# A change to a kernel

A Trainium2 kernel in Tile. Each change is traced through the code before it is run; then its result is given, and at the end why.

## The inputs

From the reference program:

~~~python
D_MODEL = 1024
BATCH = 1
SEQ = 256
DEPTH = 2
CTX_LEN = 256
GRID_W = 64
DA_HEADS = 6
DA_DIM = 32
DA_VDIM = 2 * DA_DIM
MLA_HEADS = 6
MLA_NOPE = 64
MLA_ROPE = 32
MLA_VDIM = 64
MLA_Q_RANK = 256
MLA_KV_RANK = 128
RET_HEADS = 4
RET_DIM = 64
RET_CHUNK = 128
DA_WIDTH = DA_HEADS * DA_VDIM
MLA_WIDTH = MLA_HEADS * MLA_VDIM
RET_WIDTH = RET_HEADS * RET_DIM
MIX_WIDTH = DA_WIDTH + MLA_WIDTH + RET_WIDTH
IN_SPLIT_SIZES = (DA_HEADS * 2 * DA_DIM, DA_HEADS * 2 * DA_DIM, DA_HEADS * DA_VDIM,
                  MLA_Q_RANK, MLA_KV_RANK, MLA_ROPE,
                  RET_WIDTH, RET_WIDTH, RET_WIDTH, RET_WIDTH)
IN_COLS = sum(IN_SPLIT_SIZES)
ATTN_ROT_DIM = 32
ROPE_BASE = 10000.0
Q_BLOCK = 128
N_EXPERTS = 16
N_GROUPS = 4
EXPERTS_PER_GROUP = N_EXPERTS // N_GROUPS
TOPK_GROUP = 1
TOP_K = 2
D_EXPERT = 512
ROUTED_SCALE = 1.0
N_MOD = 6
ALPHA = (2 * DEPTH) ** 0.25
BETA = (8 * DEPTH) ** -0.25
LN_EPS = 1e-5
RMS_EPS = 1e-6
~~~

The reference program's inputs, by name, type and shape:

~~~text
x: float32 [1, 256, 1024]
c: float32 [1, 1024]
ctx: float32 [1, 256, 1024]
c_ctx: float32 [1024]
w_ada: float32 [2, 1024, 6144]
b_ada: float32 [2, 6144]
w_in: float32 [2, 1024, 2592]
da_lambda: float32 [2, 4, 32]
da_subln: float32 [2, 64]
mla_q_norm: float32 [2, 256]
mla_w_uq: float32 [2, 256, 576]
mla_kv_norm: float32 [2, 128]
mla_w_ukv: float32 [2, 128, 768]
ret_decay_f: float32 [2, 4]
ret_decay_b: float32 [2, 4]
w_out: float32 [2, 1024, 1024]
ln1_g: float32 [2, 1024]
ln1_b: float32 [2, 1024]
router_w: float32 [1024, 16]
router_b: float32 [16]
exp_w1: float32 [2, 16, 1024, 512]
exp_w3: float32 [2, 16, 1024, 512]
exp_w2: float32 [2, 16, 512, 1024]
ln2_g: float32 [2, 1024]
ln2_b: float32 [2, 1024]
~~~

## The kernel

This version passes the check below. Parts that the changes do not touch are left out, as marked.

~~~python
import math
from contextlib import ExitStack
import numpy as np
import concourse.bass as bass
import concourse.tile as tile
from concourse import mybir
F32 = mybir.dt.float32
F32R = mybir.dt.float32r
BF = mybir.dt.bfloat16
I32 = mybir.dt.int32
AF = mybir.ActivationFunctionType
ALU = mybir.AluOpType
# ... lines 13 to 17 left out
LN_EPS = 1e-5
RMS_EPS = 1e-6
# ... lines 20 to 26 stand in the diff
    "q": [(0, 384)],
    "m": [(1408, 1568), (1152, 1408)],
    "kv": [(1824, 2336)],
    "qg": [(1568, 1824), (2336, 2592)],
# ... lines 31 to 69 left out
    tok = np.arange(256)
# ... lines 71 to 89 left out
    slots = np.array([s for plan in PLANS for s in sum(plan, [])])
# ... lines 91 to 93 left out
    put("beyond", np.tile(128 - caps, (128, 1)))
# ... lines 95 to 98 left out
        self.next = 0
        self.used = 0
        self.tiles = {}
        self.ring_of = {}
        self.rings = []
        self.known = len(aps)
    def add_ring(self, pool, bufs, tag, limit, halves=False, most=None):
        self.rings.append({"pool": pool, "free": bufs, "bufs": bufs, "tag": tag, "limit": limit, "halves": halves})
        self.pump(most)
    def drop_ring(self):
        r = self.rings.pop()
        assert r["free"] == r["bufs"], (r["free"], r["bufs"])
    def pump(self, most=None, after=None):
        end = min(len(self.aps), self.known) if most is None else min(len(self.aps), self.known, self.next + most)
        while self.next < end:
            n = self.next
            for r in reversed(self.rings):
                if r["free"] and n < r["limit"]:
                    break
            else:
                return
            r["free"] -= 1
            if r["halves"]:
                parts = [r["pool"].tile([128, 1024], F32R, tag=t, name=f"w{n}")[:].bitcast(F32) for t in r["tag"]]
            else:
                t = r["pool"].tile([128, 2048], F32, tag=r["tag"], name=f"w{n}", bufs=r["bufs"])
                parts = [t[:, 0:1024], t[:, 1024:2048]]
            if after is not None:
                self.nc.scalar.copy(parts[0][:, 0:1], after)
            src = self.aps[n]
            if isinstance(src, tuple):
                for p, s in zip(parts, src):
                    self.nc.sync.dma_start(p, s() if callable(s) else s)
                self.tiles[n] = parts
            else:
                self.tiles[n] = t[:, :self.widths[n]]
                self.nc.sync.dma_start(self.tiles[n], src() if callable(src) else src)
            self.ring_of[n] = r
            self.next += 1
    def take(self):
        n = self.used
        self.used += 1
        return self.tiles[n]
    def done(self, n=None):
        n = self.used - 1 if n is None else n
        self.tiles.pop(n)
        self.ring_of.pop(n)["free"] += 1
        self.pump()
# ... lines 147 to 159 left out
def build(tc, x_in, ctx_in, wada, win, wout, wexp, wqkv, rw, prm_in, bro_in, lnr, cst_in, out, dbg=None):
# ... lines 161 to 163 left out
    V, A = Engine(nc.vector, load, "V"), Engine(nc.scalar, load, "A")
    G, T, S = nc.gpsimd, nc.tensor, nc.sync
# ... lines 166 to 179 left out
        for _, w in CHUNKS:
# ... lines 181 to 215 left out
    marks = {}
# ... lines 217 to 223 left out
    marks[0] = len(aps)
# ... lines 225 to 229 left out
    marks[1] = len(aps)
    ws = Stream(nc, aps, widths)
    ws.known = marks["known", 0]
    cp = es.enter_context(tc.tile_pool(name="cp", bufs=1))
    ring = es.enter_context(tc.tile_pool(name="ring", bufs=1))
    hlp = es.enter_context(tc.tile_pool(name="hlp", bufs=4))
    ps = es.enter_context(tc.tile_pool(name="ps", bufs=2, space=PS))
# ... lines 237 to 254 left out
    ident = C("ident")
    eps_l = cp.tile([128, 1], F32, name="eps_l")
# ... lines 257 to 261 left out
    tab = cp.tile([128, 1], F32, name="tab")
# ... lines 263 to 265 left out
    def copy(out, in_, eng=None):
        if eng is None:
            n = int(np.prod(out.shape[1:]))
            eng = "A" if load["A"] + n / 1.2 + 170 < load["V"] + n / 0.96 + 70 else "V"
        if eng == "A":
            A.copy(out, in_)
        else:
            V.tensor_copy(out, in_)
    def level():
        load["A"] = load["V"] = 0.0
    def acc():
        return ps.tile([128, 512], F32, tag="acc", name="acc", bufs=2)
    def tpb():
# ... lines 279 to 290 stand in the diff
        T.matmul(o, lhsT=ll, rhs=rh, start=False, stop=stop, skip_group_check=True)
    sc32 = cp.tile([128, 8, 32], F32, name="sc32")
# ... lines 293 to 301 left out
    def scalars(pool):
        sc = pool.tile([128, 512], F32, tag="w5", name="sc", bufs=3)
        tm, t1, t2, t3, ueq = (sc[:, 24 * n:24 * n + 24] for n in range(5))
# ... lines 305 to 312 left out
        A.activation(t1, t1, AF.Exp, scale=-1.0)
        V.tensor_scalar_add(t2, t1, 1.0)
        A.activation(t3, t2, AF.Ln)
        V.tensor_scalar(ueq, t2, 1.0, None, op0=ALU.is_equal)
# ... lines 317 to 333 left out
    hsc = cp.tile([128, 2, 8, 2], F32, name="hsc")
# ... lines 335 to 338 left out
        box = {}
# ... lines 340 to 363 left out
    def gains(name, l):
        return R(name).rearrange("p (l k) -> p l k", l=2)[:, l]
# ... lines 366 to 374 left out
        tp = tpb()
# ... lines 376 to 387 left out
                V.scalar_tensor_tensor(hsc[:, 0, :, s], m[:, 1, :, s], 1.0, gains("ln2g", l - 1), op0=ALU.add,
                                       op1=ALU.mult)
                V.scalar_tensor_tensor(hsc[:, 1, :, s], m[:, 1, :, s], 1.0, gains("ln2b", l - 1), op0=ALU.add,
                                       op1=ALU.mult)
                V.tensor_add(hsc[:, 1, :, s], hsc[:, 1, :, s], m[:, 0, :, s])
    def row(dst, l, a, s):
        src = rowd[l][(a * 2 + s) * 8:(a * 2 + s) * 8 + 8, :]
        nc.scalar.dma_start(dst, bass.AP(tensor=src.tensor, offset=src.offset, ap=[[0, 128], [1, 1024]]))
    def spread(dst, src, q0, scale=1.0):
# ... lines 397 to 408 left out
    def lnrow(dst, which, l, queue=None):
        src = lnr[which, l]
        (queue or nc.scalar).dma_start(dst, bass.AP(tensor=src.tensor, offset=src.offset, ap=[[0, 128], [1, 1024]]))
    class Norm:
        def __init__(self, pool, n, bufs=2):
# ... lines 414 to 428 left out
    def rope(z, dst, cn, sn, heads, rot, pool):
        for i in range(2):
            src = z(i).rearrange("p (h d) -> p h d", d=rot)
            d = dst(i).rearrange("p (h d) -> p h d", d=rot)
            t = pool.tile([128, 512], F32, tag="w5", name="ropt", bufs=3)
            t = t[:, :heads * rot].rearrange("p (h d) -> p h d", d=rot)
            cb = C(cn)[:, rot * i:rot * i + rot].unsqueeze(1).to_broadcast([128, heads, rot])
            for o in range(2):
                sb = C(sn)[:, rot * i + o:rot * i + rot:2].unsqueeze(1).to_broadcast([128, heads, rot // 2])
                G.tensor_tensor(t[:, :, o::2], src[:, :, 1 - o::2], sb, op=ALU.mult)
            G.tensor_tensor(d, src, cb, op=ALU.mult)
            G.tensor_tensor(d, d, t, op=ALU.add)
    class Mix:
        def __init__(self, l):
            self.stack = ExitStack()
            self.pool = self.stack.enter_context(tc.tile_pool(name=f"mx{l}", bufs=1, side="right"))
        def pair(self, nm, w):
            p = self.pool
            h = p.tile([128, 8, w], F32R, tag="A", name=nm + "H")
            l1 = p.tile([128, 3, w], F32R, tag="B1", name=nm + "L1")
            l2 = p.tile([128, 5, w], F32R, tag="B2", name=nm + "L2")
            return h, [(l1, 0, 3), (l2, 3, 8)]
    def low(parts, k, n=1):
        for t, a, b in parts:
            if a <= k and k + n <= b:
                return t[:, k - a:k - a + n]
        return None
    def h_block(hH, hL, src, s, bufs_of, between=None):
        c = slice(256 * s, 256 * s + 256)
        for g in range(4):
# ... lines 459 to 465 left out
            hf = bufs_of(g)
            for kk in range(2):
                k = 2 * g + kk
                r = tp[:, 256 * kk:256 * kk + 256]
                if kk:
                    V.tensor_scalar(hf[:, kk], r, hsc[:, 0, k, s:s + 1], hsc[:, 1, k, s:s + 1], op0=ALU.mult, op1=ALU.add)
                else:
                    A.activation(hf[:, kk], r, AF.Identity, bias=hsc[:, 1, k, s:s + 1], scale=hsc[:, 0, k, s:s + 1])
            A.copy(hH[:, 2 * g:2 * g + 2, c], hf)
            for kk in range(2):
# ... lines 476 to 482 stand in the diff
        tiles = range(NT)
# ... lines 484 to 499 stand in the diff
                    o = sbig()
                    os_ = [o[:, 0:n], o[:, 512:512 + n]]
                else:
                    os_ = [acc()[:, :n] for _ in range(2)]
                box["pairs"] += 1
                for k in range(8):
                    h, lo = pieces[k // 2]
                    c = (k % 2) * w
                    for j in range(2):
# ... lines 509 to 516 stand in the diff
        project("k", 384)
# ... lines 518 to 524 stand in the diff
        V.memset(ss, 1.0)
        for i in range(4):
            junk = at.tile([128, 512], F32, name="junk", tag="w5", bufs=3)
# ... lines 528 to 534 left out
        A.activation(ss, ss, AF.Sqrt)
        for i in range(4):
            V.tensor_scalar_mul(zm[:, i, 0:128], zm[:, i, 0:128], ss[:, 0, i:i + 1])
# ... lines 538 to 546 stand in the diff
            sgm = at.tile([128, 512], F32, name="sgm", tag="w5", bufs=3)
# ... lines 548 to 553 stand in the diff
            for _ in range(n):
                if bg:
                    bg.pop(0)()
        kT = mx.tile([96, 6, 512], F32, tag="A", name="kT")
# ... lines 558 to 585 left out
                kt_ = at.tile([128, 6, 96], F32, tag="tok", name="ktok", bufs=3)
# ... lines 587 to 599 left out
                qf = at.tile([128, 6, 96], F32, tag="tok", name="qtok", bufs=3)
# ... lines 601 to 612 left out
                    r = at.tile([128, 6, 96], F32, tag="tok", name="qrtok", bufs=3)
# ... lines 614 to 632 left out
        sums = at.tile([128, NT, 16], F32, name="sums")
# ... lines 634 to 637 left out
            sq = at.tile([128, 512], F32, tag="w5", name="sq", bufs=3)
# ... lines 639 to 651 left out
            wide = at.tile([128, 512], F32, tag="w5", name="wide", bufs=3)
# ... lines 653 to 662 left out
        def scores_max(o, nkeys, scale):
# ... lines 664 to 667 left out
            P = at.tile([128, 2, 512], F32, tag="P", name="P", bufs=3)
# ... lines 669 to 674 left out
        def pv(ATs, vt, vcol, kts, dst):
            o = acc()
            for n, kt in enumerate(kts):
                for e in range(2):
# ... lines 679 to 712 stand in the diff
            nk = 512 if s == 0 else 256
            ATs = []
            for hd in range(2):
                row_ = 2 * b + hd
                AT = at.tile([128, 4, 256], F32, tag="AT", name="AT", bufs=2)
                for qt in range(2):
# ... lines 719 to 721 left out
                    for m in range(2):
                        c0 = 512 * m
# ... lines 724 to 731 left out
                    v, mxv, P = scores_max(o, nk, sc_da)
# ... lines 733 to 738 left out
                    V.scalar_tensor_tensor(P[:, 0, :nk], P[:, 1, :nk], s2, P[:, 0, :nk], op0=ALU.mult, op1=ALU.add)
                    to_keys(AT, qt, P[:, 0], nk // 128)
                    fill(per)
# ... lines 742 to 748 stand in the diff
                stack(b + 1)
            if not last:
                da(b, 1)
        while len(bg) > n_all - n_latent:
# ... lines 753 to 755 left out
        dx = hlp.tile([128, 2, 512], F32, tag="wh", name="dx")
# ... lines 757 to 766 left out
        for d_, (lp, lgx, tab, pc) in enumerate(((lpf, lgf, "cp1", "rp"), (lpb, lgb, "cm", "p"))):
# ... lines 768 to 774 left out
        for dst, src, c0 in ((rkT, zkv, 0), (rqT, zqg, 0), (gT, zqg, 256)):
# ... lines 776 to 789 left out
        jobs = [(0, 2), (0, 3), (1, 3), (1, 2), (0, 0), (1, 1)]
        for n, (d_, i) in enumerate(jobs):
            kz = at.tile([128, 4, 64], F32, tag="tok", name="kz", bufs=3)
# ... lines 793 to 801 left out
        stt = hlp.tile([128, 1024], F32, tag="wl", name="ST")
# ... lines 803 to 812 left out
        for i in tiles:
            if i % 2 == 0:
                ar = at.tile([128, 1024], F32, tag="AT", name="AR", bufs=2)
            AR.append(ar[:, 512 * (i % 2):512 * (i % 2) + 512].rearrange("p (h t) -> p h t", h=4))
            o = sbig()
            for h in range(4):
                r0 = 64 * (h % 2)
                c0 = 512 * (h % 2) + 128 * (h // 2)
# ... lines 821 to 825 left out
        for p_ in range(2):
            o = acc()
            for i in tiles:
# ... lines 829 to 835 left out
                for e in range(2):
                    T.matmul(oc[64 * e:64 * e + 64], lhsT=zkv[:, i, 256 + 128 * p_ + 64 * e:320 + 128 * p_ + 64 * e],
                             rhs=AR[i][:, 2 * e + p_], start=False, stop=True, skip_group_check=True)
            copy(mix[:, 6 + p_, :], o[:, :W])
            mean_square(6 + p_)
# ... lines 841 to 846 stand in the diff
            for e in range(2):
                h = 2 * hp + e
                o = sbig()
                for qt in range(2):
                    c0 = 512 * qt
# ... lines 852 to 859 left out
                v, mxv, P = scores_max(o, nk, sc_mla)
# ... lines 861 to 863 left out
                AT = at.tile([128, 4, 256], F32, tag="AT", name="AT", bufs=2)
# ... lines 865 to 882 left out
        while bg:
            fill(1)
# ... lines 885 to 896 stand in the diff
                for k in range(4):
                    T.transpose(tp[:, 128 * k:128 * k + 128], xT[:, 4 * n + k, 128 * i:128 * i + 128], ident)
                copy(x2[:, i, 512 * n:512 * n + 512], tp)
    mixer = Mix(0)
    at_stack = ExitStack()
    at = at_stack.enter_context(tc.tile_pool(name="at0", bufs=1, side="right"))
    xs = []
    for i in range(4):
        t = at.tile([128, 1024], F32, tag="P" if i < 3 else "AT", name="xs", bufs=3 if i < 3 else 2)
# ... lines 906 to 911 left out
    hH, hL = mixer.pair("h", 512)
# ... lines 913 to 918 stand in the diff
        W = NT * 128
        tiles = range(NT)
        ns = 1 if last else 2
# ... lines 922 to 929 stand in the diff
        def wout_half(pool, tags):
# ... lines 931 to 937 stand in the diff
        for b in by_time:
            copy(mH[:, b, :], mix[:, b, :])
            V.tensor_sub(low(mL, b)[:, 0], mix[:, b, :], mH[:, b, :].bitcast(F32))
        at_stack.close()
# ... lines 942 to 946 left out
        lnp = lns.enter_context(tc.tile_pool(name=f"lnp{l}", bufs=1))
# ... lines 948 to 954 left out
        wo = wos.enter_context(tc.tile_pool(name=f"wo{l}", bufs=4, side="right"))
# ... lines 956 to 964 left out
        tp = tpb()
# ... lines 966 to 975 left out
        rbs = ExitStack()
# ... lines 977 to 982 left out
            xT = lnp.tile([128, 8, 128], F32, tag="xT", name="xT", bufs=2)
# ... lines 984 to 1035 left out
        def small(name, shape, dt=F32):
            return rp_.tile([128] + shape, dt, name=name)
# ... lines 1038 to 1041 left out
            ab = lnp.tile([128, 2, 8], F32, name="ab")
# ... lines 1043 to 1057 left out
        lo_ = small("lo", [NT * 4, 2])
# ... lines 1059 to 1061 left out
        g2 = small("g2", [NT * 4])
# ... lines 1063 to 1066 left out
        V.tensor_tensor(g2, g2, g3, op=ALU.max)
# ... lines 1068 to 1114 left out
            V.tensor_tensor(t, t, bc("beyond"), op=ALU.mult)
# ... lines 1116 to 1124 left out
        V.tensor_tensor(s256, key.unsqueeze(1).to_broadcast(bc3), key.unsqueeze(2).to_broadcast(bc3), op=ALU.is_gt)
        V.reduce_sum(rank, s256, axis=AX.X)
# ... lines 1127 to 1135 left out
        _, regs = nc.values_load_multi_w_load_instructions(
            eidi[0:1, 0:16], engines=[mybir.EngineType.SP], min_val=0, max_val=NE - 1,
            skip_runtime_bounds_check_because="the numbers of the sixteen experts")
        slot_expert.update({(l, s): r for s, r in enumerate(regs)})
        ws.known = marks[l]
# ... lines 1141 to 1148 left out
        ex = exs.enter_context(tc.tile_pool(name=f"ex{l}", bufs=1))
# ... lines 1150 to 1158 left out
        def tiles_beyond():
            nxf = small("nxf", [1])
            V.reduce_sum(nxf, VX.rearrange("p m e -> p (m e)"), axis=AX.X)
            nxi = small("nxi", [1], I32)
            V.tensor_copy(nxi, nxf)
            return nc.values_load(nxi[0:1, 0:1], min_val=0, max_val=16 * NM,
                                  skip_runtime_bounds_check_because="at most so many tiles for each expert")
# ... lines 1166 to 1229 left out
        halves = [slice(512 * n, 512 * n + 512) for n in range(2)]
        plan = PLANS[l]
        NX = len(plan)
        Os, OTs, gms, xs_of, us, ys_of = {}, {}, {}, {}, {}, {}
        only_pe = {mybir.EngineType.PE}
# ... lines 1235 to 1256 left out
            def take(dst):
                for n, (_, p0, np_) in enumerate(plan[t]):
                    V.tensor_copy(dst[p0:p0 + np_], o[p0:p0 + np_, 2 * n:2 * n + 1])
# ... lines 1260 to 1273 left out
        def wsplit(raw):
            h = hlp.tile([128, 1024], F32R, tag="wh", name="wh")
            lo = hlp.tile([128, 1024], F32R, tag="wl", name="wl")
            A.copy(h, raw)
            c = 1024 - PF
            V.tensor_tensor(lo[:, :c], raw[:, :c], h[:, :c].bitcast(F32), op=ALU.subtract)
            G.tensor_tensor(lo[:, c:], raw[:, c:], h[:, c:].bitcast(F32), op=ALU.subtract)
            return h, lo
# ... lines 1282 to 1311 left out
        def hidden(t):
# ... lines 1313 to 1316 left out
            uH = ex.tile([128, 4, 128], F32R, tag="uH", name="uH", bufs=2)
            d = uH.rearrange("p k t -> p (k t)")
            if len(plan[t]) == 1:
                uL = ex.tile([128, 4, 128], F32R, tag="uL", name="uL", bufs=2)
                A.copy(d, tp)
                V.tensor_sub(uL.rearrange("p k t -> p (k t)"), tp, d.bitcast(F32))
                us[t] = uH, uL
# ... lines 1324 to 1333 stand in the diff
                        raw = ws.take()
                    h, lo = wsplit(raw[:, 1024 * (kk % 2):1024 * (kk % 2) + 1024])
                    mm6([(o[:, halves[n]], uH[:, kk, :], uL[:, kk, :], h[:, halves[n]], lo[:, halves[n]])
                         for n in range(2)], kk == 0, kk == 3, (0, 1, 2))
                    if kk % 2:
                        ws.done()
# ... lines 1340 to 1345 stand in the diff
                        for r0, r1, e in groups(t):
                            T.matmul(o[r0:r1, halves[n]], lhsT=u[:, kk, r0:r1], rhs=raw[e][:, halves[n]],
                                     start=(kk == 0), stop=(kk == 3), skip_group_check=True)
# ... lines 1349 to 1366 stand in the diff
        gates_of()
        cnt = small("cnt", [16])
# ... lines 1369 to 1375 left out
        def at_slots():
            by_slot(cnt, pp[:, 16 * NT:16 * NT + 16])
            for i in tiles:
                by_slot(gts[:, i, :, 0], gt[:, i])
            end = small("end", [16])
            V.tensor_tensor(end, cnt, CL("thr"), op=ALU.is_gt)
            V.tensor_tensor(end, end, CL("beyond"), op=ALU.mult)
# ... lines 1383 to 1390 stand in the diff
            for n in range(2):
                nc.scalar.dma_start(gains1[8 * n:8 * n + 8], lnr[n, l].rearrange("(k c) -> k c", c=128))
            def first_gain(which, op):
                lr = ex.tile([128, 1024], F32, name="lr")
# ... lines 1395 to 1415 left out
            def combine(j, n, dst):
                yH, yL = ys_of[j][n]
                for i in tiles:
                    oc = acc()
                    OT = OTs[j][:, 128 * i:128 * i + 128]
                    T.matmul(oc, lhsT=OT, rhs=yH, start=True, stop=False, skip_group_check=True)
                    T.matmul(oc, lhsT=OT, rhs=yL, start=False, stop=True, skip_group_check=True)
                    d = dst(i)[:, halves[n]]
                    V.tensor_add(d, d, oc)
            def combines(j):
                return [lambda n=n: combine(j, n, lambda i: f[:, i]) for n in range(2)]
# ... lines 1427 to 1437 left out
            with tc.manual_schedule(engines=only_pe):
# ... lines 1439 to 1461 left out
                for n in range(2):
                    combine(NX - 1, n, lambda i: x1[:, i])
            rows2 = ring2.tile([128, 2048], F32, tag="w", name="rows2", bufs=RB[l][1])
            g2r, b2r = rows2[:, 0:1024], rows2[:, 1024:2048]
            lnrow(g2r, 2, l, S)
# ... lines 1467 to 1473 stand in the diff
                for i in tiles:
                    T.transpose(gp[:, 128 * i:128 * i + 128], O[i], ident)
# ... lines 1476 to 1480 left out
                xo = ex.tile([128, 8, 128], F32, name="xo", tag="x", bufs=2)
                pick(xo, O)
                yy = sbig()
                beyond_products((xo[:, 0:4], xo[:, 4:8]), ei, yy, from_ring)
                for n in range(2):
                    yo = ex.tile([128, 512], F32, tag="yH", name="yo", bufs=2)
# ... lines 1487 to 1502 left out
        else:
            tmpi = small("tmpi", [1])
            NXG = 3
# ... lines 1506 to 1546 left out
                        t = tile2("uL", "t")[:, 0]
# ... lines 1548 to 1552 left out
            def combine(t, k, share=False):
                c = slice(128 * (k % 4), 128 * (k % 4) + 128)
                oc = acc()
                for n, y in enumerate(ys_of[t][k // 4]):
                    T.matmul(oc, lhsT=y[:, c], rhs=OTs[t], start=(n == 0), stop=(n == 1), skip_group_check=True)
# ... lines 1558 to 1565 stand in the diff
            with tc.manual_schedule(engines=only_pe):
                for t in range(2):
                    ones_at(t)
                    lists(t)
# ... lines 1570 to 1576 stand in the diff
                tokens(0)
                for t in range(NX):
                    steps = combines(t - 2) if t > 1 else [[] for _ in range(4)]
# ... lines 1580 to 1586 left out
                    more = [[], [lambda t=t: lists(t + NXG)], [], [lambda t=t: to_tokens(t + NXG)]]
                    if t + NXG >= NX:
                        more = [[]] * 4
                    if t:
                        down(t - 1, more)
                    else:
# ... lines 1593 to 1599 stand in the diff
                    V.tensor_scalar(O[i], C("iota"), pj[:, i:i + 1], None, op0=ALU.is_equal)
                ll = acc()
# ... lines 1602 to 1605 left out
                ot = rp_.tile([128, W], F32R, tag="OT", name="ot", bufs=NXG + 3)[:].bitcast(F32)
                transposed_ones(ot, O)
# ... lines 1608 to 1620 stand in the diff
                x = xT[:, s, k]
                T.matmul(means[s], lhsT=mean_of.to_broadcast([128, 128]), rhs=x, start=(k == 0), stop=(k == 7),
                         skip_group_check=True)
                if k == 0:
                    sums[s] = ex.tile([128, 256], F32, name=f"sums{s}")
                sq = tile2("uH", "sq")[:, 0] if k else sums[s]
# ... lines 1627 to 1692 stand in the diff
_IN = ["x_in", "ctx_in", "wada", "win", "wout", "wexp", "wqkv", "rw", "prm", "bro", "lnr", "cst"]
def layout(i):
# ... lines 1695 to 1700 left out
    parts = []
# ... lines 1702 to 1730 left out
def kernel(**inputs):
# ... lines 1732 to 1735 left out
    args = [nc.dram_tensor(f"in_{n}_dram", arrays[n].shape, F32, kind="ExternalInput").ap() for n in _IN]
    args.append(nc.dram_tensor("out_0_dram", (256, 1024), F32, kind="ExternalOutput").ap())
# ... lines 1738 to 1741 left out
~~~

## The check

Each version is built for the chip and then run in the instruction-level simulator with its race detector on. The run must end, and the outputs must be finite and agree with the reference within bounds. A version can fail by a data race, a semaphore race, a deadlock, NaN or inf, wrong values, a read of memory that it has not written, or a refusal by the build. The simulator fills memory that was never written with NaN and refuses most reads of bytes that still belong to an earlier tile. Tile gives a tile its slot at its first write; tiles of one tag take their slots in the order in which the code first writes them, while other ready work may be reordered; a deadlock over slots is found when the kernel is built.

## Change 1, to the kernel above

~~~diff
--- before.py
+++ after.py
@@ -20,7 +20,7 @@
 LAM_INIT = [0.8 - 0.6 * math.exp(-0.3 * l) for l in range(DEPTH)]
 NE = 16
 BIG = 8192.0
-CHUNKS = [("q", 384), ("k", 384), ("v", 384), ("m", 416), ("kv", 512), ("qg", 512)]
+CHUNKS = [("q", 384), ("k", 384), ("v", 384), ("m", 416), ("qg", 512), ("kv", 512)]
 CHUNK_COLS = {
     "k": [(384, 768)],
     "v": [(768, 1152)],
@@ -279,12 +279,23 @@
         return ps.tile([128, 512], F32, tag="tp", name="tp", bufs=2)
     def sbig():
         return ps.tile([128, 1024], F32, tag="s", name="s", bufs=2)
-    def split(raw, n, pool=None, tags=("wh", "wl"), sub=None):
-        h = (pool or hlp).tile([128, 1024], F32R, tag=tags[0], name=tags[0])
-        lo = (pool or hlp).tile([128, 1024], F32R, tag=tags[1], name=tags[1])
-        A.copy(h[:, :n], raw)
+    def split(raw, n, pool=None, tags=("wh", "wl"), sub=None, high=None, into=None):
+        h, lo = into() if into else ((pool or hlp).tile([128, 1024], F32R, tag=t, name=t) for t in tags)
+        if high is None:
+            A.copy(h[:, :n], raw)
+        else:
+            high.tensor_copy(h[:, :n], raw)
         (sub or V).tensor_tensor(lo[:, :n], raw, h[:, :n].bitcast(F32), op=ALU.subtract)
         return h[:, :n], lo[:, :n]
+    def split_win(w, sub=(None, None), into=None):
+        pieces = []
+        for half in range(2):
+            raw = ws.take()
+            for q in range(2):
+                pieces.append(split(raw[:, 2 * q * w:2 * q * w + 2 * w], 2 * w, sub=sub[half],
+                                    into=(into or {}).get(2 * half + q)))
+            ws.done()
+        return pieces
     def mm3(o, lh, ll, rh, rl, start, stop):
         T.matmul(o, lhsT=lh, rhs=rh, start=start, stop=False, skip_group_check=True)
         T.matmul(o, lhsT=lh, rhs=rl, start=False, stop=False, skip_group_check=True)
@@ -476,7 +487,7 @@
                 k = 2 * g + kk
                 (G if kk else V).tensor_tensor(low(hL, k)[:, 0, c], hf[:, kk], hH[:, k, c].bitcast(F32),
                                                op=ALU.subtract)
-    def attention(l, mx, at, hH, hL, mix):
+    def attention(l, mx, at, hH, hL, ready=()):
         last = l == DEPTH - 1
         NT = 2 if last else 4
         W = NT * 128
@@ -484,16 +495,15 @@
         level()
         z = {}
         box = {"pairs": 0}
-        def project(name, w):
+        def project(name, w, into=None, between=None):
             nt = NT if name in ("q", "qg") else 4
             t = at.tile([128, nt, w], F32, name="z" + name, tag="z" + name)
             z[name] = t
-            pieces = []
-            for half in range(2):
-                raw = ws.take()
-                for q in range(2):
-                    pieces.append(split(raw[:, 2 * q * w:2 * q * w + 2 * w], 2 * w, sub=G if l and name == "q" and half else V))
-                ws.done()
+            pieces = list(ready) if name == "q" else []
+            if not pieces:
+                pieces = split_win(w, into=into)
+            if between is not None:
+                box["between"] = between()
             for p_ in range(nt // 2):
                 n = 160 if name == "m" and last and p_ else w
                 if box["pairs"] % 2:
@@ -509,8 +519,47 @@
                         i = 2 * p_ + j
                         mm3(os_[j], hH[:, k, 128 * i:128 * i + 128], low(hL, k)[:, 0, 128 * i:128 * i + 128],
                             h[:, c:c + n], lo[:, c:c + n], k == 0, k == 7)
+                    if between is not None:
+                        next(box["between"], None)
                 for j in range(2):
                     copy(t[:, 2 * p_ + j, :n], os_[j])
+        stacks = {}
+        def stack_steps(b):
+            if b not in stacks:
+                KK = [hlp.tile([128, 2, 512], F32R, tag="wh", name="KK") for _ in range(2)]
+                QF = [hlp.tile([128, 2, 512], F32R, tag="wl", name="QF") for _ in range(2)]
+                QR = at.tile([128, 4, 256], F32R, tag="QR", name="QR", bufs=1)
+                stacks[b] = (KK, QF, [QR[:, 0:2], QR[:, 2:4]])
+            KK, QF, QR = stacks[b]
+            jobs = [(KK, 128 * i, z["k"][:, i], False) for i in range(2)]
+            for i in range(2):
+                jobs += [(QF, 128 * i, z["q"][:, i], True), (KK, 256 + 128 * i, z["k"][:, 2 + i], False)]
+            if not last:
+                jobs += [(QF, 256 + 128 * i, z["q"][:, 2 + i], True) for i in range(2)]
+            jobs += [(QR, 128 * i, qrot[:, i], True) for i in range(2)]
+            parts = {}
+            def prepare(n):
+                dst, c0, src, isq = jobs[n]
+                s4 = parts[n] = at.tile([128, 4, 4, 32], F32R, tag="tok", name="s4", bufs=3)
+                sv = src[:, 128 * b:128 * b + 128].rearrange("p (h d) -> p h d", d=32)
+                sv = sv.unsqueeze(2).to_broadcast([128, 4, 2, 32])
+                hi_, lo_ = (s4[:, :, 0::2], s4[:, :, 1::2]) if isq else (s4[:, :, 0:2], s4[:, :, 2:4])
+                A.copy(hi_, sv)
+                (G if n % 3 else V).tensor_tensor(lo_, sv, hi_.bitcast(F32), op=ALU.subtract)
+            def turn(n):
+                dst, c0, src, isq = jobs[n]
+                s4 = parts.pop(n)
+                tp = tpb()
+                for h in range(4):
+                    T.transpose(tp[:, 128 * h:128 * h + 128], s4[:, h].rearrange("p r d -> p (r d)").bitcast(F32), ident)
+                t2 = tp.rearrange("p (g h t) -> p g h t", g=2, t=128)
+                for g in range(2):
+                    copy(dst[g][:, :, c0:c0 + 128], t2[:, g])
+            return [lambda n=n: prepare(n) for n in range(len(jobs))], [lambda n=n: turn(n) for n in range(len(jobs))]
+        def stack(b):
+            for prepare, turn in zip(*(rest.pop(b, None) or stack_steps(b))):
+                prepare()
+                turn()
         qrot = at.tile([128, 2, 384], F32, name="qrot")
         project("q", 384)
         rope(lambda i: z["q"][:, i], lambda i: qrot[:, i], "C2d", "S2d", 12, 32, at)
@@ -518,7 +567,7 @@
         rope(lambda i: z["k"][:, i], lambda i: z["k"][:, i], "C2d", "S2d", 12, 32, at)
         project("v", 384)
         if last:
-            second_norm(0)
+            second_norm(0, at)
         project("m", 416)
         zm = z["m"]
         ss = at.tile([128, 2, 4], F32, name="ss")
@@ -538,9 +587,6 @@
             if i in tiles:
                 V.tensor_scalar_mul(zm[:, i, 160:416], zm[:, i, 160:416], ss[:, 1, i:i + 1])
         rope(lambda i: zm[:, i, 128:160], lambda i: zm[:, i, 128:160], "C2d", "S2d", 1, 32, at)
-        project("kv", 512)
-        zkv = z["kv"]
-        rope(lambda i: zkv[:, i, 0:256], lambda i: zkv[:, i, 0:256], "C2r", "S2r", 4, 64, at)
         project("qg", 512)
         zqg = z["qg"]
         for i in tiles:
@@ -548,6 +594,40 @@
             A.activation(sgm[:, :256], zqg[:, i, 256:512], AF.Sigmoid)
             V.tensor_mul(zqg[:, i, 256:512], zqg[:, i, 256:512], sgm[:, :256])
         rope(lambda i: zqg[:, i, 0:256], lambda i: zqg[:, i, 0:256], "C2r", "S2r", 4, 64, at)
+        room = at.tile([128, 8, W], F32R, name="room", tag="mix")
+        spare = [room.rearrange("p a t -> p (a t)")[:, 1024 * n:1024 * n + 1024] for n in range(NT)]
+        def in_at(*tags):
+            return lambda: [at.tile([128, 1024], F32R, tag=t, name="w" + t, bufs=3 if t == "P" else 2) for t in tags]
+        def in_mix(n):
+            return lambda: spare[n:n + 2]
+        into = {2: in_at("P", "P"), 3: in_at("P", "AT")}
+        into.update({1: in_mix(0)} if last else {0: in_mix(0), 1: in_mix(2)})
+        def first_stacks():
+            prepare, turn = stack_steps(0)
+            n0 = len(turn)
+            more = stack_steps(1)
+            prepare += more[0][:-2]
+            turn += more[1][:-2]
+            rest[1] = more[0][-2:], more[1][-2:]
+            for _ in range(2):
+                prepare.pop(0)()
+            yield
+            while turn:
+                for _ in range(per_step):
+                    if prepare:
+                        prepare.pop(0)()
+                    if turn:
+                        turn.pop(0)()
+                yield
+        rest = {}
+        per_step = 1
+        with tc.manual_schedule(engines={mybir.EngineType.PE}):
+            project("kv", 512, into, first_stacks)
+            for _ in box["between"]:
+                pass
+        zkv = z["kv"]
+        rope(lambda i: zkv[:, i, 0:256], lambda i: zkv[:, i, 0:256], "C2r", "S2r", 4, 64, at)
+        mix = at.tile([128, 8, W], F32, name="mix", tag="mix")
         level()
         bg = []
         def fill(n):
@@ -679,34 +759,6 @@
                     T.matmul(o[64 * e:64 * e + 64, :256], lhsT=vt[:, kt, vcol + 64 * e:vcol + 64 * e + 64],
                              rhs=ATs[e][:, n, :], start=(n == 0), stop=(n == len(kts) - 1), skip_group_check=True)
             copy(dst, o[:, :256])
-        stacks = {}
-        def stack(b):
-            if b not in stacks:
-                KK = [hlp.tile([128, 2, 512], F32R, tag="wh", name="KK") for _ in range(2)]
-                QF = [hlp.tile([128, 2, 512], F32R, tag="wl", name="QF") for _ in range(2)]
-                QR = at.tile([128, 4, 256], F32R, tag="QR", name="QR", bufs=1)
-                stacks[b] = (KK, QF, [QR[:, 0:2], QR[:, 2:4]])
-            KK, QF, QR = stacks[b]
-            jobs = []
-            for i in range(2):
-                jobs += [(QR, 128 * i, qrot[:, i], True), (KK, 128 * i, z["k"][:, i], False)]
-            for i in range(2):
-                jobs += [(QF, 128 * i, z["q"][:, i], True), (KK, 256 + 128 * i, z["k"][:, 2 + i], False)]
-            if not last:
-                jobs += [(QF, 256 + 128 * i, z["q"][:, 2 + i], True) for i in range(2)]
-            for n, (dst, c0, src, isq) in enumerate(jobs):
-                s4 = at.tile([128, 4, 4, 32], F32R, tag="tok", name="s4", bufs=3)
-                sv = src[:, 128 * b:128 * b + 128].rearrange("p (h d) -> p h d", d=32)
-                sv = sv.unsqueeze(2).to_broadcast([128, 4, 2, 32])
-                hi_, lo_ = (s4[:, :, 0::2], s4[:, :, 1::2]) if isq else (s4[:, :, 0:2], s4[:, :, 2:4])
-                A.copy(hi_, sv)
-                (G if n % 2 else V).tensor_tensor(lo_, sv, hi_.bitcast(F32), op=ALU.subtract)
-                tp = tpb()
-                for h in range(4):
-                    T.transpose(tp[:, 128 * h:128 * h + 128], s4[:, h].rearrange("p r d -> p (r d)").bitcast(F32), ident)
-                t2 = tp.rearrange("p (g h t) -> p g h t", g=2, t=128)
-                for g in range(2):
-                    copy(dst[g][:, :, c0:c0 + 128], t2[:, g])
         sc_da = 32 ** -0.5
         def da(b, s):
             KK, QF, QR = stacks[b]
@@ -742,7 +794,6 @@
                 ATs.append(AT)
             pv(ATs, z["v"], 128 * b, range(4) if s == 0 else (2, 3), mix[:, b, 256 * s:256 * s + 256])
         per = 1
-        stack(0)
         for b in range(3):
             da(b, 0)
             if b < 2:
@@ -841,6 +892,7 @@
             G.tensor_tensor(mix[:, 6 + p_, :], mix[:, 6 + p_, :], gT[:, p_, :], op=ALU.mult)
             fill(1)
         sc_mla = 96 ** -0.5
+        level()
         def mla(hp, s):
             nk = 512 if s == 0 else 256
             ATs = []
@@ -885,12 +937,15 @@
         V.reciprocal(Rr[:, :, 14:16], sums[:, :, 14:16])
         rescale(5)
         dump(f"mix{l}", mix)
+        return mix
     x1t = {}
-    def second_norm(l):
+    def second_norm(l, pool):
         xT, x2 = x1t["T"][:, 0], x1t["t"]
+        g = pool.tile([128, 512], F32, tag="w5", name="g2", bufs=3)
+        for n, name in enumerate(("ln2g", "ln2b")):
+            V.tensor_copy(g[:, 8 * n:8 * n + 8], gains(name, l))
         for k in range(8):
-            V.tensor_scalar(xT[:, k], xT[:, k], gains("ln2g", l)[:, k:k + 1], gains("ln2b", l)[:, k:k + 1], op0=ALU.mult,
-                            op1=ALU.add)
+            V.tensor_scalar(xT[:, k], xT[:, k], g[:, k:k + 1], g[:, 8 + k:9 + k], op0=ALU.mult, op1=ALU.add)
         for i in range(2):
             for n in range(2):
                 tp = tpb()
@@ -913,6 +968,7 @@
     for s in range(2):
         h_block(hH, hL, xs[2 * s:2 * s + 2], s,
                 lambda g: at.tile([128, 2, 256], F32, tag="w5", name="hf", bufs=3))
+    ready = ()
     for l in range(DEPTH):
         last = l == DEPTH - 1
         NT = 2 if last else 4
@@ -922,8 +978,7 @@
         if l:
             at_stack = ExitStack()
             at = at_stack.enter_context(tc.tile_pool(name=f"at{l}", bufs=1, side="right"))
-        mix = at.tile([128, 8, W], F32, name="mix")
-        attention(l, mixer.pool, at, hH, hL, mix)
+        mix = attention(l, mixer.pool, at, hH, hL, ready)
         level()
         mH, mL = mixer.pair("m", W)
         pieces = []
@@ -931,7 +986,7 @@
             for half in range(2):
                 raw = ws.take()
                 for q in range(2):
-                    pieces.append(split(raw[:, 1024 * q:1024 * q + 1024], 1024, pool, tags))
+                    pieces.append(split(raw[:, 1024 * q:1024 * q + 1024], 1024, pool, tags, V if pool else G, high=None if pool else G))
                 ws.done()
         wout_half(None, ("wh", "wl"))
         by_time = (0, 1, 2, 6, 7, 3, 4, 5)
@@ -1324,10 +1379,35 @@
             else:
                 copy(d.bitcast(F32), tp)
                 us[t] = uH[:].bitcast(F32)
-        def down(t, between=((),) * 4, final=None):
-            o = sbig()
+        def down(t, between=((),) * 4, final=None, pieces=None):
             u = us.pop(t)
+            ys_of[t] = []
+            def parts_of(src, n):
+                yH = ex.tile([128, 512], F32R, tag="yH", name="yH", bufs=2)
+                yL = ex.tile([128, 512], F32R, tag="yL", name="yL", bufs=2)
+                if final is not None:
+                    ym = ex.tile([128, 512], F32, tag="u", name="ym", bufs=2)
+                    V.tensor_mul(ym, src, final[:, halves[n]])
+                    src = ym
+                A.copy(yH, src)
+                V.tensor_sub(yL, src, yH.bitcast(F32))
+                ys_of[t].append((yH, yL))
+            if pieces is not None:
+                uH, uL = u
+                for n in range(2):
+                    o = sbig()[:, 0:512]
+                    for kk in range(4):
+                        h, lo = pieces[kk]
+                        for j, (lh, r) in enumerate(((uH, h), (uH, lo), (uL, h))):
+                            T.matmul(o, lhsT=lh[:, kk, :], rhs=r[:, halves[n]], start=(kk == 0 and j == 0),
+                                     stop=(kk == 3 and j == 2), skip_group_check=True)
+                        if kk % 2:
+                            for s in between[2 * n + kk // 2]:
+                                s()
+                    parts_of(o, n)
+                return
             if len(plan[t]) == 1:
+                o = sbig()
                 uH, uL = u
                 for kk in range(4):
                     if kk % 2 == 0:
@@ -1340,6 +1420,7 @@
                     for s in between[kk]:
                         s()
             else:
+                o = sbig()
                 for kk in range(4):
                     raw = ws.take()
                     for n in range(2):
@@ -1349,18 +1430,8 @@
                     ws.done()
                     for s in between[kk]:
                         s()
-            ys_of[t] = []
             for n in range(2):
-                yH = ex.tile([128, 512], F32R, tag="yH", name="yH", bufs=2)
-                yL = ex.tile([128, 512], F32R, tag="yL", name="yL", bufs=2)
-                src = o[:, halves[n]]
-                if final is not None:
-                    ym = ex.tile([128, 512], F32, tag="u", name="ym", bufs=2)
-                    V.tensor_mul(ym, src, final[:, halves[n]])
-                    src = ym
-                A.copy(yH, src)
-                V.tensor_sub(yL, src, yH.bitcast(F32))
-                ys_of[t].append((yH, yL))
+                parts_of(o[:, halves[n]], n)
         def from_ring():
             t = ringb.tile([128, 2048], F32, tag="w", name="wo", bufs=RB[l][0])
             return t[:, 0:1024], t[:, 1024:2048]
@@ -1383,8 +1454,9 @@
             V.tensor_tensor(end, end, cnt, op=ALU.add)
             for m in range(NM):
                 V.tensor_scalar(VX[:, m, :], end, 128.0 * (m + 1), None, op0=ALU.is_gt)
+            return tiles_beyond()
         if last:
-            at_slots()
+            beyond = at_slots()
             f = x1t["f"]
             G.memset(f, 0.0)
             gains1 = ex.tile([16, 128], F32, name="gains1")
@@ -1467,7 +1539,7 @@
             lnrow(b2r, 3, l, S)
             for _ in range(3):
                 ws.drop_ring()
-            with tc.For_i(0, tiles_beyond(), 1):
+            with tc.For_i(0, beyond, 1):
                 ei, pj, gj = next_beyond()
                 gp = acc()
                 O = [ones_beyond(i, pj) for i in tiles]
@@ -1558,8 +1630,6 @@
                 add_to_stream(k, oc, share)
             def tile2(tag, name):
                 return ex.tile([128, 2, 256], F32, tag=tag, name=name, bufs=2)
-            def from_hlp():
-                return [hlp.tile([128, 1024], F32R, tag=t, name="wo")[:].bitcast(F32) for t in ("wh", "wl")]
             def combines(t):
                 return [[lambda k=k: combine(t, k) for k in (2 * q, 2 * q + 1)] for q in range(4)]
             level()
@@ -1570,7 +1640,7 @@
                 ws.pump(after=gms[1])
                 for t in range(2):
                     to_tokens(t)
-                at_slots()
+                beyond = at_slots()
                 ones_at(2)
                 lists(2)
                 to_tokens(2)
@@ -1593,7 +1663,14 @@
                         for x in sum(more, []):
                             x()
                 hidden(NX - 1)
-            with tc.For_i(0, tiles_beyond(), 1):
+                pieces = []
+                for c in range(2):
+                    raw = ws.take()
+                    pieces += [wsplit(raw[:, 1024 * q:1024 * q + 1024]) for q in range(2)]
+                    ws.done()
+            for _ in range(2):
+                ws.drop_ring()
+            with tc.For_i(0, beyond, 1):
                 ei, pj, gj = next_beyond()
                 O = [rp_.tile([128, 128], F32, tag="O", name="O", bufs=2 * NT) for _ in tiles]
                 for i in tiles:
@@ -1608,13 +1685,16 @@
                 xo = ex.tile([128, 8, 128], F32R, tag="xH", name="xo")[:].bitcast(F32)
                 place(xo, xg[0])
                 yy = sbig()
-                beyond_products((xo[:, 0:4], xo[:, 4:8]), ei, yy, from_hlp)
+                beyond_products((xo[:, 0:4], xo[:, 4:8]), ei, yy, from_ring)
                 yo = ex.tile([128, 8, 128], F32R, tag="xL", name="yo")[:].bitcast(F32)
                 V.tensor_scalar_mul(yo, yy.rearrange("p (k c) -> p k c", c=128), gpl)
                 for k in range(8):
                     oc = acc()
                     T.matmul(oc, lhsT=yo[:, k], rhs=ot, start=True, stop=True)
                     add_to_stream(k, oc)
+            ws.rings[0]["limit"] = 10 ** 9
+            ws.known = marks["known", 1]
+            ws.pump()
             means = [tpb()[:, 0:256] for _ in range(2)]
             sums = {}
             def stats_of(s, k):
@@ -1627,66 +1707,83 @@
                 A.activation(sq, x, AF.Square)
                 if k:
                     (G if s else V).tensor_tensor(sums[s], sums[s], sq, op=ALU.add)
-            with tc.manual_schedule(engines=only_pe):
-                down(NX - 1, combines(NX - 2))
-                for k in range(8):
-                    combine(NX - 1, k, True)
-                    if k:
-                        stats_of(0, k - 1)
-                stats_of(0, 7)
-                for k in range(8):
-                    stats_of(1, k)
-            for _ in range(2):
-                ws.drop_ring()
-            ws.rings[0]["limit"] = 10 ** 9
-            ws.known = marks["known", 1]
-            ws.pump()
-            A.activation(tab, sums[0][:, 0:1], AF.Sqrt, bias=eps_l, scale=0.0)
-            stats = []
-            st = sbig()
-            for s in range(2):
-                row_ = small(f"mean{s}", [256])
+            abs_, stats, norm = {}, {}, {}
+            def by_token(s):
+                row_ = ex.tile([128, 256], F32, name=f"mean{s}")
                 A.copy(row_[0:1], means[s][0:1])
-                o = st[:, 512 * s:512 * s + 4]
+                norm[s] = sbig()
+                o = norm[s][:, 0:4]
                 for i in range(2):
                     c = slice(128 * i, 128 * i + 128)
                     T.matmul(o[:, i:i + 1], lhsT=row_[0:1, c], rhs=one[0:1], start=True, stop=True, skip_group_check=True)
                     T.matmul(o[:, 2 + i:3 + i], lhsT=sums[s][:, c], rhs=mean_of, start=True, stop=True, skip_group_check=True)
-                mv = small(f"mv{s}", [4])
-                ab_ = small(f"ab{s}", [2, 2])
+                mv = ex.tile([128, 4], F32, name=f"mv{s}")
+                ab_ = abs_[s] = ex.tile([128, 2, 2], F32, name=f"ab{s}")
                 V.tensor_copy(mv, o)
                 V.tensor_tensor(ab_[:, 0], mv[:, 0:2], mv[:, 0:2], op=ALU.mult)
                 V.scalar_tensor_tensor(ab_[:, 0], mv[:, 2:4], LN_EPS, ab_[:, 0], op0=ALU.add, op1=ALU.subtract)
                 V.reciprocal(ab_[:, 0], ab_[:, 0])
                 A.activation(ab_[:, 0], ab_[:, 0], AF.Sqrt)
                 V.scalar_tensor_tensor(ab_[:, 1], mv[:, 0:2], -1.0, ab_[:, 0], op0=ALU.mult, op1=ALU.mult)
-                tp = acc()
+            def on_partitions(s):
+                tp = norm[s] = norm[s][:, 512:1024]
                 for a in range(2):
                     for i in range(2):
                         c = 256 * a + 128 * i
-                        T.matmul(tp[:, c:c + 128], lhsT=ab_[:, a, i:i + 1].to_broadcast([128, 128]), rhs=ident,
+                        T.matmul(tp[:, c:c + 128], lhsT=abs_[s][:, a, i:i + 1].to_broadcast([128, 128]), rhs=ident,
                                  start=True, stop=True, skip_group_check=True)
-                r = tile2("yH", "r")
-                A.copy(r.rearrange("p a t -> p (a t)"), tp)
-                stats.append(r)
-            rbs.close()
-            mixer = Mix(l + 1)
-            hH, hL = mixer.pair("h", 512)
-            for s in range(2):
-                c = slice(256 * s, 256 * s + 256)
-                for g in range(4):
-                    x = xT[:, s, 2 * g:2 * g + 2]
+                stats[s] = tile2("yH", "r")
+                A.copy(stats[s].rearrange("p a t -> p (a t)"), tp)
+            with tc.manual_schedule(engines={mybir.EngineType.DVE, mybir.EngineType.PE}):
+                down(NX - 1, combines(NX - 2), pieces=pieces)
+                for k in range(8):
+                    combine(NX - 1, k, True)
+                    if k:
+                        stats_of(0, k - 1)
+                stats_of(0, 7)
+                for k in range(2):
+                    stats_of(1, k)
+                A.activation(tab, sums[0][:, 0:1], AF.Sqrt, bias=eps_l, scale=0.0)
+            ready = split_win(CHUNKS[0][1], (G, None))
+            with tc.manual_schedule(engines={mybir.EngineType.DVE, mybir.EngineType.PE, mybir.EngineType.Activation}):
+                by_token(0)
+                for k in range(2, 6):
+                    stats_of(1, k)
+                on_partitions(0)
+                for k in range(6, 8):
+                    stats_of(1, k)
+            with tc.manual_schedule(engines={mybir.EngineType.DVE, mybir.EngineType.Activation}):
+                rbs.close()
+                mixer = Mix(l + 1)
+                hH, hL = mixer.pair("h", 512)
+                hfs = {}
+                def normalise(n, s, k0, k1):
+                    x = xT[:, s, k0:k1]
+                    sh = [128, k1 - k0, 256]
+                    src = norm[s].rearrange("p (a t) -> p a t", a=2) if (n, s) == (0, 0) else stats[s]
                     for a, op in ((0, ALU.mult), (1, ALU.add)):
-                        (G if g % 2 and a else V).tensor_tensor(x, x, stats[s][:, a:a + 1].to_broadcast([128, 2, 256]), op=op)
-                    hf = tile2(("u", "uH", "uL")[g % 3], "hf")
-                    for kk in range(2):
-                        k = 2 * g + kk
-                        A.activation(hf[:, kk], x[:, kk], AF.Identity, bias=hsc[:, 1, k, s:s + 1], scale=hsc[:, 0, k, s:s + 1])
-                    A.copy(hH[:, 2 * g:2 * g + 2, c], hf)
-                    for kk in range(2):
-                        k = 2 * g + kk
-                        (G if kk else V).tensor_tensor(low(hL, k)[:, 0, c], hf[:, kk], hH[:, k, c].bitcast(F32),
-                                                       op=ALU.subtract)
+                        (G if n > 1 and n % 2 and a else V).tensor_tensor(x, x, src[:, a:a + 1].to_broadcast(sh), op=op)
+                def modulate(n, s, k0, k1):
+                    hf = hfs[n] = tile2(("u", "uH", "uL")[n % 3], "hf")
+                    for k in range(k0, k1):
+                        A.activation(hf[:, k - k0], xT[:, s, k], AF.Identity, bias=hsc[:, 1, k, s:s + 1],
+                                     scale=hsc[:, 0, k, s:s + 1])
+                    A.copy(hH[:, k0:k1, 256 * s:256 * s + 256], hf[:, 0:k1 - k0])
+                def lower(n, s, k0, k1):
+                    for k in range(k0, k1):
+                        (G if k % 2 else V).tensor_tensor(low(hL, k)[:, 0, 256 * s:256 * s + 256], hfs[n][:, k - k0],
+                                                          hH[:, k, 256 * s:256 * s + 256].bitcast(F32), op=ALU.subtract)
+                jobs = [(0, 0, 1), (0, 1, 2)] + [(s, k, k + 2) for s in range(2) for k in range(0, 8, 2) if s or k]
+                normalise(0, *jobs[0])
+                for n, j in enumerate(jobs):
+                    modulate(n, *j)
+                    if n + 1 < len(jobs):
+                        normalise(n + 1, *jobs[n + 1])
+                    lower(n, *j)
+                    if n == 0:
+                        by_token(1)
+                    if n == 1:
+                        on_partitions(1)
         exs.close()
         hps.close()
     es.close()
~~~

### Trace

1. The diff, in order.
 - `CHUNKS`: "qg" now stands before "kv" (weight stream order and widths).
 - `split` gains `high` and `into`; `split_win` takes two stream tiles and gives four (h, lo) pieces in hlp "wh"/"wl" or in given tiles.
 - `attention` drops its `mix` argument and takes `ready`; `project` gains `into` and `between`; `stack` becomes `stack_steps` plus `stack` (tags "wh", "wl", "QR", "tok", PSUM "tp").
 - `second_norm` takes a pool; "qg" is projected before "kv"; kv pieces go to `room` (tag "mix") and to tags "P" and "AT"; stacks 0 and 1 are interleaved with kv.
 - `mix` is created after kv and returned; `level()` is added before `mla`; gains are copied into a "w5" tile.
 - `wout_half` rounds with G when no pool is given.
 - `down` gains `pieces` and the helper `parts_of`.
 - `at_slots` returns `tiles_beyond()`.
 - Layer 0's tail: early takes, early `drop_ring`, `from_ring`, new `by_token` and `on_partitions`, an early split of q, a reordered normalisation.

2. Does the stream order agree with its readers? Projects run q, k, v, m, qg, kv, and `CHUNKS` lists exactly that. Widths come from `for _, w in CHUNKS`, and `CHUNK_COLS` is keyed by name. qg and kv both have width 512. The host packing lines are left out; a fixed order there would be the only mismatch. Layer 1's q is taken by `ready`, and `pieces = list(ready) if name == "q" else []` then skips a second take, so the count of takes stays right. In layer 0 `ready = ()` leads to `split_win`.

3. Are the `into` buffers large enough and distinct? Layer 0: W=512, so `room` has 8*512=4096 columns and four spares of 1024. Piece 0 takes spares 0 and 1, piece 1 spares 2 and 3, piece 2 two "P", piece 3 one "P" and one "AT". That is three P (bufs=3) and one AT (bufs=2). A piece is 2*512=1024 columns, an exact fit. Layer 1: W=256, 2048 columns, two spares, for piece 1; piece 0 falls to hlp through `.get(0)` being None. P and AT tiles of the attention are first written later, after the kv matmuls in code order, so they wait on reads that do not depend on them.

4. `mix` shares the single "mix" slot with `room`. Is it written before room's readers end? Its first write is in `da`/`pv`, in code after `project("kv", ...)`. The slot passes only once the kv matmuls have read `room`, and those need nothing from `mix`. No cycle. Every write to `mix` follows its new definition, and the caller binds the returned tile.

5. Do the hlp slots suffice with two stacks open, PE being in written order? Each stack needs two "wh" and two "wl"; bufs=4.
 - Layer 0: kv uses no hlp piece, so 2+2=4 fits once qg's pieces are released. The qg matmuls do not wait for the stacks.
 - Layer 1: piece 0 holds one "wh", so five are wanted. Jobs per stack: 2+4+2=8. The first `next` only prepares two jobs. Pair 0: k=1..7 run turns 0..6. Pair 1: k=0 runs turn 7, k=1 runs turn 8, the first of stack 1. Turn 8 writes `KK[0]` and `KK[1]` of stack 1; the second needs piece 0's slot.
 - Piece 0 is read by `pieces[k // 2]` for k=0 and 1; its last read, pair 1 at k=1, comes before `next(box["between"], None)` in that trip. PE therefore passes the last reader before turn 8. The "wl" slot frees at the same point, and QF of stack 1 comes later still. This closes with no trip to spare, but it closes.

6. "tok" has three slots. After two prepares, each step does prepare n+2 and then turn n: three live at most, and turn n's transposes free the oldest. Layer 0 has 10+8=18 turns and 15 steps inside kv; `for _ in box["between"]` runs the rest.

7. QR has one slot. Stack 1's two QR jobs are held in `rest[1]` and run by `stack(1)` after `da(0, 0)`, which is QR's last reader for b=0. `rest.pop(b, None) or stack_steps(b)` yields a pair of lists in either case, and the lambdas keep their own `parts`. Stack 2's KK waits for `da(0, 1)`, written before it. No block.

8. PSUM during kv: accumulators sit in "acc" or "s", transposes in "tp", so a transpose's start does not clear an open group's bits. The Trainium skill's page on PSUM has `first_mm` clear only the bank it touches, and these are separate banks.

9. `split(..., high=G)`: G reads the raw SBUF tile and writes an hlp tile, both SBUF, so the GpSimd bar on PSUM is not touched. `lo` is `raw - h` on the same engine, with Tile ordering the read after the write.

10. Early takes in layer 0: two tiles are taken after `hidden(NX - 1)`, four `wsplit` results fill the four "wh" and four "wl" slots, and both takes are done. The old `down(NX - 1)` took the same two in its single-expert branch. `PLANS` is left out, so that this tile holds one expert rests on unseen text. `drop_ring` asserts all slots free: with `known` at `marks[0]` nothing later has been pumped, and every earlier take is done.

11. Does the loop over `beyond` need hlp while it is full? The buffer source changed from `from_hlp` to `from_ring`, whose ring has just been dropped. The body of `beyond_products` is left out; its printed arguments ask for no other weight buffer. `beyond` is loaded after the last printed write of VX, before the loop, as its value requires.

12. `down` with pieces: for n=0 the steps run combines k=0..3, which read `ys_of[NX - 2][0]`; then `parts_of(o, 0)` takes a "yH" slot. With two slots, that slot is the first y's, whose readers have been written already. For n=1, k=4..7 read the second y, then `parts_of(o, 1)`. DVE and PE order match the data order. No deadlock.

13. The statistics: `means` hold both "tp" slots until `by_token`; nothing between asks for "tp". `by_token(0)` under fixed PE, DVE and ACT order: ACT copy, PE, DVE, ACT Sqrt, DVE; each waits backwards only. `norm[s]` takes the two "s" slots; `on_partitions` writes columns 512..1023, another bank from columns 0..3.

14. `rbs.close()` now precedes `by_token(1)`. Does it use rp_ tiles? `mean`, `mv` and `ab` moved to `ex`, closed later. They add about 2 KiB to `ex` and take as much out of rp_; the total cannot be formed.

15. `normalise(0)` reads `norm[0]` in PSUM on V, with one PSUM and one SBUF input; the VectorE rule allows at most one from PSUM. G is chosen only for n>1, where the source is SBUF `stats`. s=1 begins at n=5, after `on_partitions(1)` at n=1. Jobs 0 and 1 write only `hf[:, 0]` and read only `hf[:, 0:1]`, so no unwritten half is read. ACT order: modulate(0), row copy, Sqrt, modulate(1), stats copy; all inputs come from earlier items.

16. `ready` needs hlp slots freed by `down`, which is written before it; `ws.pump()` after `known` supplies the raws. Its split is 768 wide, and `project` slices c up to 384+384=768. The slots stay held until layer 1's q, and no printed line in between wants them.

17. Weighing: no printed line shows a fault. The riskiest access is stack 1's KK in layer 1, closed by the k=1 turn order of step 5. What remains is unseen: the space in `ex`, `PLANS`, and `beyond_products`. The forecast is that the version passes.

Verdict before the run: it passes the check (chance of passing: 77 in 100).

### Result

The version passed the check.

## Why change 1 passed

A near version deadlocked:

~~~text
DeadlockException: Deadlock detected!
Tile w160_8196 (needed by I-8197, InstDMACopy from kernel.py::135) is waiting for a slot of tag 'w' of pool 'ring' (bufs=3); all of that tag's slots are held by w157_7522, w158_7600, w159_7610.
Tile KK_7626 (needed by I-7755, InstTensorCopy from kernel.py::158) is waiting for a slot of tag 'wh' of pool 'hlp' (bufs=4); all of that tag's slots are held by KK_7620, KK_7621, KK_7625, wh_7594.
Tile s4_7782 (needed by I-7783, InstTensorCopy from kernel.py::158) is waiting for a slot of tag 'tok' of pool 'at1' (bufs=3); all of that tag's slots are held by s4_7746, s4_7756, s4_7772.
[cut]
~~~

From that version to this one:

~~~diff
--- before.py
+++ after.py
@@ -488,5 +488,5 @@
                 (G if kk else V).tensor_tensor(low(hL, k)[:, 0, c], hf[:, kk], hH[:, k, c].bitcast(F32),
                                                op=ALU.subtract)
-    def attention(l, mx, at, hH, hL, mix, ready=()):
+    def attention(l, mx, at, hH, hL, ready=()):
         last = l == DEPTH - 1
         NT = 2 if last else 4
@@ -595,6 +595,6 @@
             V.tensor_mul(zqg[:, i, 256:512], zqg[:, i, 256:512], sgm[:, :256])
         rope(lambda i: zqg[:, i, 0:256], lambda i: zqg[:, i, 0:256], "C2r", "S2r", 4, 64, at)
-        spare = [mix[:, 2 * n:2 * n + 2].rearrange("p a t -> p (a t)").bitcast(F32R) for n in range(4)] if not last else [
-            mix[:, 4 * n:4 * n + 4].rearrange("p a t -> p (a t)").bitcast(F32R) for n in range(2)]
+        room = at.tile([128, 8, W], F32R, name="room", tag="mix")
+        spare = [room.rearrange("p a t -> p (a t)")[:, 1024 * n:1024 * n + 1024] for n in range(NT)]
         def in_at(*tags):
             return lambda: [at.tile([128, 1024], F32R, tag=t, name="w" + t, bufs=3 if t == "P" else 2) for t in tags]
@@ -621,5 +621,5 @@
                 yield
         rest = {}
-        per_step = 2 if last else 1
+        per_step = 1
         with tc.manual_schedule(engines={mybir.EngineType.PE}):
             project("kv", 512, into, first_stacks)
@@ -628,4 +628,5 @@
         zkv = z["kv"]
         rope(lambda i: zkv[:, i, 0:256], lambda i: zkv[:, i, 0:256], "C2r", "S2r", 4, 64, at)
+        mix = at.tile([128, 8, W], F32, name="mix", tag="mix")
         level()
         bg = []
@@ -937,4 +938,5 @@
         rescale(5)
         dump(f"mix{l}", mix)
+        return mix
     x1t = {}
     def second_norm(l, pool):
@@ -977,6 +979,5 @@
             at_stack = ExitStack()
             at = at_stack.enter_context(tc.tile_pool(name=f"at{l}", bufs=1, side="right"))
-        mix = at.tile([128, 8, W], F32, name="mix")
-        attention(l, mixer.pool, at, hH, hL, mix, ready)
+        mix = attention(l, mixer.pool, at, hH, hL, ready)
         level()
         mH, mL = mixer.pair("m", W)
~~~

The tightest place is layer 1's second KK tile of stack 1. Tag "wh" of `hlp` has four slots: stack 0 holds two KK, kv's piece 0 holds one, and stack 1 wants two more, five in all.

In layer 1 stack 0 gives 8 jobs, so turn 8 is stack 1's first. The first `next` only prepares, so with `per_step = 1`, counting trips and turns from 0, trip t runs turn t-1. Turn 8 falls in trip 9, pair 1 at k=1. There the last matmuls on piece 0 (`pieces[k // 2]`, k = 0 and 1) are issued before `next(box["between"], None)`. PE is kept in written order by `manual_schedule`, so the slot can be freed first.

The near version's `per_step = 2 if last else 1` puts turn 8 in trip 5, pair 0 at k=5, before piece 0's pair 1 readers. Its message reports this: KK_7626 waits for "wh" of `hlp`, and the pool `at1` of s4_7782 places it in layer 1. The four slots are held by KK_7620, KK_7621, KK_7625 and wh_7594. Turn 8's copy stalls and PE likely stops at later transposes without a "tp" slot, ahead of the matmuls that would release wh_7594. The waits for s4_7782 and w160 likely follow from it.

The rule comes from code and message: on an engine held to written order, a slot's last reader must precede work that depends on that slot's next tile.

On a chip. No chip run of this version is shown, and a pass in the simulator leaves that open.

The trace in hindsight. The forecast was right. Step 5 decided it: turn 8 after piece 0's last read at pair 1, k=1, "with no trip to spare". Its counts hold: 8 jobs, turn 8 at pair 1, k=1, five tiles for four slots.

Step 7 is false for layer 1: "Stack 2's KK waits for `da(0, 1)`". `if not last:` skips that call there, so the wait is on `da(0, 0)`; the order still holds.

Step 7's "QR's last reader" rests on the left-out body of `da`; step 10 on unseen `PLANS`, step 11 on the unseen `beyond_products`. The pass settles space, the single-expert last tile and those buffers, for this simulated run.

To carry over. When transposes that open new slots are interleaved with matmuls on an engine held to written order, number the trips and check that the old slot's last reader comes before the first step that needs the new tile.
